# A change to a kernel

A Trainium2 kernel in raw Bass. Each change is traced through the code before it is run; then its result is given, and at the end why.

## The inputs

From the reference program:

~~~python
D_MODEL = 1024
BATCH = 1
SEQ = 1024
DEPTH = 2
DEC_BATCH = 1
DEC_SEQ = 64
PAST_LEN = 256
CHUNK = 64
HEAD_DIM = 64
D_MIX = D_MODEL
RMS_EPS = 1e-6
NEG_INF = -1e30
N_EVEN = (DEPTH + 1) // 2
N_ODD = DEPTH // 2
H_A = (D_MIX // 2) // HEAD_DIM
KVH_A = 2
G_A = H_A // KVH_A
WINDOW = 128
A_LEFT = WINDOW // CHUNK
A_KEEP = min(WINDOW, PAST_LEN)
T5_BUCKETS = 32
T5_MAX_DIST = 128
C_B = D_MIX // 2
H_B = C_B // HEAD_DIM
DECAY_LORA = 64
ICLR_LORA = 64
VRES_LORA = 32
GATE_LORA = 128
LNX_EPS = 64e-5
B_SPLITS = (C_B, DECAY_LORA, C_B, C_B, ICLR_LORA, GATE_LORA)
B_PROJ = sum(B_SPLITS)
H_C = (D_MIX // 2) // HEAD_DIM
C_LEFT = 8
C_KEEP = min(C_LEFT * CHUNK, PAST_LEN)
REL_CLIP = 128
C_D = D_MIX // 2
CONV_W = 31
LN_EPS = 1e-5
D_FF = -(-8 * D_MODEL // (3 * 256)) * 256
E_SPLITS = (H_A * HEAD_DIM, KVH_A * HEAD_DIM, KVH_A * HEAD_DIM, B_PROJ)
O_SPLITS = (H_C * HEAD_DIM, H_C * HEAD_DIM, H_C * HEAD_DIM, 2 * C_D)
E_IN = sum(E_SPLITS)
O_IN = sum(O_SPLITS)
~~~

The reference program's inputs, by name, type and shape:

~~~text
x_prompt: float32 [1, 1024, 1024]
x_sample: float32 [1, 64, 1024]
cache_a_k: float32 [1, 1, 128, 2, 64]
cache_a_v: float32 [1, 1, 128, 2, 64]
state_b_wkv: float32 [1, 1, 8, 64, 64]
state_b_shift: float32 [1, 1, 1792]
cache_c_k: float32 [1, 1, 256, 8, 64]
cache_c_v: float32 [1, 1, 256, 8, 64]
state_d_conv: float32 [1, 1, 30, 512]
norm_mix_g: float32 [2, 1024]
norm_ffn_g: float32 [2, 1024]
norm_final_g: float32 [1024]
t5_table: float32 [32, 8]
w_in_e: float32 [1, 1024, 2560]
w_out_e: float32 [1, 1024, 1024]
a_sink: float32 [1, 8]
b_mu: float32 [1, 1792]
b_w0: float32 [1, 512]
b_w2: float32 [1, 64, 512]
b_a0: float32 [1, 512]
b_a2: float32 [1, 64, 512]
b_g2: float32 [1, 128, 512]
b_kk: float32 [1, 512]
b_ka: float32 [1, 512]
b_rk: float32 [1, 8, 64]
b_lnx_w: float32 [1, 512]
b_lnx_b: float32 [1, 512]
b_v0: float32 [0, 512]
b_v1: float32 [0, 512, 32]
b_v2: float32 [0, 32, 512]
w_in_o: float32 [1, 1024, 2560]
w_out_o: float32 [1, 1024, 1024]
c_rel_table: float32 [1, 8, 257]
d_dw_w: float32 [1, 31, 512]
d_dw_b: float32 [1, 512]
d_ln_g: float32 [1, 512]
d_ln_b: float32 [1, 512]
ffn_w_gate: float32 [2, 1024, 2816]
ffn_w_up: float32 [2, 1024, 2816]
ffn_w_down: float32 [2, 2816, 1024]
~~~

## The kernel

This version passes the check below. Parts that the changes do not touch are left out, as marked.

~~~python
from contextlib import ExitStack
import numpy as np
import concourse.bass as bass
from concourse import mybir
F32 = mybir.dt.float32
F32R = mybir.dt.float32r
ACT = mybir.ActivationFunctionType
ALU = mybir.AluOpType
AX = mybir.AxisListType.X
ds = bass.ds
P = 128
D = 1024
KT = D // P
SEQ = 1024
DEC = 64
NT = SEQ + DEC
CHUNK = 64
HD = 64
PAIRS = 4
# ... lines 20 to 26 left out
PBW = 1 + SEQ + 1 + DEC
W1 = PBW - 1
G3 = W1 // 3
WP = W1 - DEC + P
BLOCKS = 9
WAVE = 3
SLOTS = 3
TURN_LAG, VALUE_LAG = 2, 3
# ... lines 35 to 40 left out
LN_EPS = 1e-5
# ... lines 42 to 44 left out
UW = 2 * (TAPS - 1) + NT
# ... lines 46 to 54 left out
class Chain:
# ... lines 56 to 65 left out
    def loop(self, start, end, per, body):
# ... lines 67 to 70 left out
        first = self.n
# ... lines 72 to 74 left out
        assert self.n - first == per, (self.n - first, per)
        self.extra = 0
        self.n = first + per * (end - start)
def trunk(nc, d):
    ctx = ExitStack()
    with ctx:
        def at(name, shape, offset, dt=F32):
            return nc.alloc_sbuf_tensor_at(name, shape, dt, offset=offset, align_bytes=4)
        def sem(name):
            return ctx.enter_context(nc.semaphore(name))
        tok = 4 * NT
        H0 = 16512
        TMP0 = H0 + 2 * KT * tok
        tmp_bytes = 2 * tok + 4 * 384 * (3 + 2 + 2)
        BIG0 = TMP0 + tmp_bytes
        big_bytes = 12 * tok + 4 * 4 * UW + 4 * tok
        WR0 = BIG0 + big_bytes
        CO0 = WR0 + 6 * 4 * D
        h_hi = at("h_hi", [P, KT, NT], H0, F32R)
        h_lo = at("h_lo", [P, KT, NT], H0 + KT * tok, F32R)
        sumsq = at("sumsq", [P, NT], TMP0)
        rstd = at("rstd", [P, NT], TMP0 + tok)
        o = TMP0 + 2 * tok
        gate_t = at("gate_t", [P, NG, 384], o)
        up_t = at("up_t", [P, 2, 384], o + 4608)
        hid_t = at("hid_t", [P, 2, 384], o + 7680)
        shift_t = at("shift_t", [P, 2, W1], o)
        sq_t = gate_t
        x = at("x", [P, KT, NT], BIG0)
        hid0 = BIG0 + 8 * 4 * PBW
        hid_hi = at("hid_hi", [P, HID, NT], hid0, F32R)
        hid_lo = at("hid_lo", [P, HID, NT], hid0 + HID * tok, F32R)
        pb = at("pb", [P, NPB, PBW], BIG0)
        akvq = at("akvq", [P, 6, NT], BIG0 + NPB * 4 * PBW)
        cproj = at("cproj", [P, 12, NT], BIG0)
        u_buf = at("u_buf", [P, 4, UW], BIG0 + 12 * tok)
        z_buf = at("z_buf", [P, 4, NT], BIG0 + 12 * tok + 16 * UW)
        w_raw = [at(f"w_raw{s}", [P, KT, P], WR0 + s * 4 * D) for s in range(2)]
        w_hi = [at(f"w_hi{s}", [P, KT, P], WR0 + (2 + s) * 4 * D, F32R) for s in range(2)]
        w_lo = [at(f"w_lo{s}", [P, KT, P], WR0 + (4 + s) * 4 * D, F32R) for s in range(2)]
        cursor = [CO0]
# ... lines 116 to 118 left out
        def const(name, shape):
            size = 4 * int(np.prod(shape[1:]))
            if cursor[0] < keep_out[1] and cursor[0] + size > keep_out[0]:
                cursor[0] = keep_out[1]
            t = at(name, shape, cursor[0])
            cursor[0] += size
            return t
        ident = const("ident", [P, P])
        flip = const("flip", [P, P])
        ones = const("ones", [P, P])
# ... lines 129 to 137 left out
        rw_par = const("rw_par", [P, PAIRS, 9])
        rw_eps = const("rw_eps", [P, 2])
        conv_par = const("conv_par", [P, 4, TAPS + 3])
        sink = const("sink", [P, 8])
        zc0 = cursor[0]
        zc = at("zc", [P, ZW], zc0)
        vec_sb = const("vec_sb", [P, VEC_A + VEC_C])
        assert cursor[0] <= nc.sbuf_usable_end, (cursor[0], nc.sbuf_usable_end)
        cursor[0] = H0
        wa2 = at("wa2", [P, PAIRS * P], TMP0)
        g2 = at("g2", [P, PAIRS * P], TMP0 + 4 * PAIRS * P)
        keep_out[:] = [TMP0, TMP0 + 8 * PAIRS * P]
# ... lines 150 to 153 left out
        spare0 = cursor[0]
# ... lines 155 to 157 left out
        spare_end = cursor[0]
        sa0 = cursor[0]
        sa = [const("sa0", [P, 2, WAVE, 6, CHUNK])]
        bt_level = const("bt_level", [P, LEVELS - 1, 2 * WAVE, CHUNK])
        y_mid = at("y_mid", [P, W1], sa0)
        y_var = at("y_var", [P, W1], sa0 + 4 * W1)
# ... lines 164 to 166 left out
        akv = [const("akv0", [P, 2, WAVE, HD]), at("akv1", [P, 2, WAVE, HD], zc0)]
        sa += [at("sa1", [P, 2, WAVE, 6, CHUNK], spare0)]
        tm1 = spare0 + 4 * 2 * WAVE * 6 * CHUNK
        tm += [[at(f"tm1{b}", [P, 4, P], tm1 + 16 * P * b if b < 2 else zc0 + 24 * HD) for b in range(WAVE)]]
        assert tm1 + 2 * 16 * P <= spare_end and 6 * HD + 4 * P <= VEC_A + VEC_C
        wz = const("wz", [P, 2, WAVE, 2, HD])
        r_eff = const("r_eff", [P, WAVE, 2, CHUNK])
        m_all = const("m_all", [P, 2 * WAVE, HD])
        m_diag0 = cursor[0]
        m_diag = const("m_diag", [P, 2 * WAVE, HD])
        h_all = const("h_all", [P, 2 * WAVE, HD])
        s_all = const("s_all", [P, 2 * WAVE + 1, HD])
        bk_hat = const("bk_hat", [P, 2, WAVE * P])
        decay_end = const("decay_end", [P, 2 * BLOCKS])
        centre = const("centre", [P, P])
        state_in = const("state_in", [P, PAIRS, HD])
        state_out = const("state_out", [P, 2, PAIRS, HD])
        assert cursor[0] <= BIG0 , (cursor[0], BIG0)
        keep_out[:] = [0, 0]
        def attention_memory(tag, nb, heads, cache_blocks, v_width, heads_k, pt_blocks, vt_slots):
            cursor[0] = H0
            cols = nb * P + heads
# ... lines 189 to 195 stand in the diff
            return m
        mem_a = attention_memory("a", 2, 1, 1, P, 1, 4, 1)
# ... lines 198 to 206 stand in the diff
        table_a = const("table_a", [P, 8])
        table_c = const("table_c", [P, 3, 8])
        sq_first = const("sq_first", [P, KT, NT])
        assert cursor[0] <= WR0, (cursor[0], WR0)
        PS = ctx.enter_context(nc.psum_tensor("PS", [P, 8, 512], F32))
        x_home = nc.dram_tensor("x_home", (P, KT, NT), F32, kind="Internal").ap()
        vec_rows = [nc.dram_tensor(f"vec_rows{i}", (8, P, n), F32, kind="Internal") for i, n in enumerate((VEC_A, VEC_C))]
        names = """first_sums first_squares gains_loaded consts_loaded w_loaded0 w_loaded1 w_hi_ready w_lo_ready product_done evac_done
            h_hi_ready h_lo_ready sq_done sum_done stat_done stat_read ms_ready rstd_ready gate_ready
            u_ready hid_ready hid_hi_ready hid_lo_ready dve_chain barrier stored x_saved y_ready
            vec_done vec_copied vec_stored
            rw_loaded low_mixed squashed low_done sg_ready cum_ready exp_ready ksq_ready
            kks_ready ss_done log_ready root_ready affine_ready ymid_ready rk_ready bonus_done hat_ready tm_done tm_ready ab_done sa_ready
            x_init bt_ready y_done ysb_ready xprod_done xadd akv_done akv_ready wz_done wz_ready reff_done
            r_ready mh_done mdiag_ready hbd_ready mbd_ready s_init s_done s_new yb_done y_stored mean_done
# ... lines 222 to 228 stand in the diff
        x_loaded = [sem(f"x_loaded{g}") for g in range(NG)]
        stages = [("w_e", 20, KT, 0), ("w_oe", 8, KT, 0)]
        for k0, kn in FFN_GROUPS:
            stages += [("w_gu0", 2 * kn, KT, 2 * k0), ("w_d0", 8, kn, k0)]
        stages += [("w_o", 20, KT, 0), ("w_oo", 8, KT, 0)]
# ... lines 234 to 239 left out
        S_IN = [0, 2 + 2 * len(FFN_GROUPS)]
        def stage_groups(layer):
            first = S_IN[layer] + 2
            return [(first + 2 * i, first + 2 * i + 1, k0, kn) for i, (k0, kn) in enumerate(FFN_GROUPS)]
# ... lines 244 to 248 left out
        def pe_tile(pe, n, slot, kn, hi, lo, before=None):
# ... lines 250 to 264 left out
        def pe_stage(pe, s, hi, lo, before=None, norm=None):
# ... lines 266 to 278 left out
        def pe_first(pe):
# ... lines 280 to 289 left out
            for bank, c0, cn in ((6, 0, 512), (7, 512, VEC_C - 512)):
                if bank == 7:
                    pe.wait_ge(sm["vec_copied"], 1)
                for k in range(3):
                    last = pe.matmul(PS[0:8, bank, 0:cn], table_c[:, k, :], pick_c[:, k, c0:c0 + cn],
# ... lines 295 to 298 left out
        def pe_stats(pe, norm):
            for g, (c0, cn) in enumerate(GROUPS):
# ... lines 301 to 307 left out
                pe.matmul(PS[:, 6 + n % 2, 0:cn], ones[:, :], (sumsq if norm else rstd)[:, c0:c0 + cn],
# ... lines 309 to 315 left out
        def sp_tile(sp, s, slot, i):
            name, _, kn, first = stages[s]
# ... lines 318 to 320 left out
            src = d[name][i + first, :, :, :] if not name.startswith("w_d") else d[name][i, :, first:first + kn, :]
            sp.dma_start(w_raw[slot][:, 0:kn, :], src).then_inc(w_loaded[slot], 16)
# ... lines 323 to 331 left out
        def act_hi(act, j, slot, base, kn):
# ... lines 333 to 335 left out
            act.activation(w_hi[slot][:, 0:kn, :], w_raw[slot][:, 0:kn, :], ACT.Copy).then_inc(sm["w_hi_ready"], 1)
        def act_stage(act, s, work=None, begun=False, turn=None):
# ... lines 338 to 346 left out
            for slot in range(2):
# ... lines 348 to 350 left out
                if slot and turn:
                    turn()
                if n < n_tiles:
                    act_hi(act, 0, slot, bases[s + 1], tiles_k[n])
        def act_turn(act, norm, h, s):
            def turn():
# ... lines 357 to 359 left out
            return turn
# ... lines 361 to 386 left out
        def act_h(act, norm, h, order):
            for i, g in order:
                c0, cn = GROUPS[g]
                wait_x(act, norm, i, g)
                act.activation(h_hi[:, ds(i, 1), c0:c0 + cn], x[:, ds(i, 1), c0:c0 + cn], ACT.Copy,
                               scale=gains[:, norm, ds(i, 1)]).then_inc(sm["h_hi_ready"], 1)
        def dve_h(dve, norm, h, order, first):
            for n, (i, g) in enumerate(order):
                c0, cn = GROUPS[g]
                dve.wait_ge(sm["h_hi_ready"], first + (n + 1))
# ... lines 397 to 414 left out
        def act_first(act):
            def part(g, first, end):
                act_h(act, 0, 0, [(i, g) for i in range(first, end)])
# ... lines 418 to 445 left out
        def act_rstd(act, norm):
# ... lines 447 to 449 left out
            for g, (c0, cn) in enumerate(GROUPS):
                act.wait_ge(sm["ms_ready"], norm * NG + g + 1)
                act.activation(rstd[:, c0:c0 + cn], rstd[:, c0:c0 + cn], ACT.Exp, scale=-0.5)\
# ... lines 453 to 598 left out
        def dve_residual(dve, s, after=None, turn=None):
# ... lines 600 to 631 left out
        def dve_concat(dve, layer, first):
            for n, (i, g) in enumerate(by_group):
                dve.wait_ge(sm["h_hi_ready"], first + n + 1)
# ... lines 635 to 659 left out
        def act_squash(act):
            def work(j, slot):
                if isinstance(j, int) and j == stages[0][1] // 2 - 1 and slot:
                    act.wait_ge(sm["low_mixed"], 1)
                    act.activation(pb[0:HD, 12, 1:PBW], pb[0:HD, 12, 1:PBW], ACT.Tanh).then_inc(sm["squashed"], 1)
                    act.activation(pb[:, 13, 1:PBW], pb[:, 13, 1:PBW], ACT.Sigmoid).then_inc(sm["squashed"], 1)
            return work
        def rwkv_act(act):
# ... lines 668 to 688 left out
            def rate_gate(p):
# ... lines 690 to 692 left out
                bank = 0 if p else 3
# ... lines 694 to 712 left out
            def main(p, f):
                if p is not None:
                    act.wait_ge(sm["log_ready"], 2 * p if p else 1)
                    act.activation(kk_[:, 0:W1], kk_[:, 0:W1], ACT.Exp, scale=-0.5).then_inc(sm["root_ready"], 1)
                    act.wait_ge(sm["cum_ready"], p + 1)
                    act.activation(pinv[:, 0:W1], kt_[:, 0:W1], ACT.Exp, scale=DECAY).then_inc(sm["exp_ready"], 1)
# ... lines 719 to 723 left out
                if p is not None:
                    act.activation(at_rt[:, 1, 0:W1], kt_[:, 0:W1], ACT.Exp, scale=-DECAY).then_inc(sm["exp_ready"], 1)
                if f is not None:
# ... lines 727 to 729 left out
                    act.wait_ge(sm["log_ready"], 2 * f + 3 if p is not None else 2 * PAIRS)
                    act.activation(y_var[:, :], y_var[:, :], ACT.Exp, scale=-0.5).then_inc(sm["vroot_ready"], 1)
            def phase(m, back, front):
# ... lines 733 to 744 left out
                if front is not None:
                    for blk in range(WAVE):
                        act.wait_ge(sm["tm_done"], 3 * qf + (blk + 1))
                        act.activation(tm[front % 2][blk][:, :, :], PS[:, TM_BANKS[blk], :].rearrange("p (a b) -> p a b", a=4),
                                       ACT.Copy).then_inc(sm["tm_ready"], 1)
# ... lines 750 to 752 left out
                if back is not None:
                    act.wait_ge(sm["mh_done"], qb + 1)
                    act.activation(h_all[:, :, :].rearrange("p (b a) c -> p b a c", a=2),
                                   PS[:, 4:6, WAVE * HD:2 * WAVE * HD].rearrange("p a (b c) -> p b a c", c=HD),
                                   ACT.Copy).then_inc(sm["hbd_ready"], 1)
# ... lines 758 to 765 left out
                act.activation(akv[front % 2][:, :, :, :].rearrange("p h b c -> p (h b c)"), PS[:, 1, 0:6 * HD],
                               ACT.Copy).then_inc(sm["akv_ready"], 1)
                for l in range(LEVELS - 1):
                    for h in range(2):
                        act.wait_ge(sm["y_done"], 10 * qf + (2 * l + h + 1))
                        act.activation(y_sb[:, h, :, :].rearrange("p b c -> p (b c)"),
                                       PS[:, 2 * h, 0:WAVE * CHUNK], ACT.Copy).then_inc(sm["ysb_ready"], 1)
# ... lines 773 to 775 left out
        def rwkv_pool(pool):
            pool.wait_ge(sm["gated"], 1)
            for m in range(PAIRS):
                for w in range(3):
# ... lines 780 to 783 left out
                    pool.tensor_tensor(m_diag[:, :, :], eye[:, :].unsqueeze(1).broadcast_to([P, 2 * WAVE, CHUNK]),
                                       decay_end[:, 2 * WAVE * w:2 * WAVE * (w + 1)].unsqueeze(2)
                                       .broadcast_to([P, 2 * WAVE, CHUNK]), ALU.mult).then_inc(sm["mdiag_ready"], 1)
        def rwkv_pe(pe):
# ... lines 788 to 794 left out
            def decay_low(p):
                spread(wa2[0:HD, p * P:(p + 1) * P], halves[0], low, 0).then_inc(sm["low_done"], 1)
            def rate_low(p):
                if p:
                    pe.wait_ge(sm["sg_ready"], 2 * p + 1)
                spread(wa2[HD:P, p * P:(p + 1) * P], halves[1], low, 0 if p else 3).then_inc(sm["low_done"], 1)
# ... lines 801 to 836 left out
            values = pb[:, :, :].rearrange("p a c -> p (a c)")
            def intra(w, b):
                bank = 2 if b % 2 == 0 else 0
# ... lines 840 to 951 left out
            def phase(m, back, front):
# ... lines 953 to 990 left out
                if front is None:
                    for c in range(steps):
                        state(m, back, c)
                        if c == 1 and m + 1 < PAIRS:
# ... lines 995 to 1011 left out
        def rwkv_dve(dve, chain):
# ... lines 1013 to 1016 left out
            dve.scalar_tensor_tensor(centre[:, :], head_ones[:, :], -1.0 / HD, ident[:, :], ALU.mult, ALU.add)
# ... lines 1018 to 1025 left out
            def scan(p, first, count):
                if first == 0:
                    dve.wait_ge(sm["sg_ready"], 2 * p + 1)
                for c in range(first, min(first + count, NC)):
                    c0 = c * CHUNK if c < SEQ // CHUNK else W1 - DEC
                    scanned[p] = chain.step(dve.tensor_tensor_scan(kt_[:, c0:c0 + CHUNK], ones[:, 0:CHUNK],
# ... lines 1032 to 1034 left out
            def main(p, f):
                if p is not None:
                    n = chain.step(dve.memset(kt_[:, SEQ:W1 - DEC], 0.0))
# ... lines 1038 to 1056 left out
                    dve.tensor_copy(decay_end[:, 0:nq].unsqueeze(2),
# ... lines 1058 to 1078 left out
            def hats(w):
                for blk, n, c0 in wave_runs(w):
                    ends = decay_end[:, 2 * (WAVE * w + blk):2 * (WAVE * w + blk + n)]
                    for i, src in enumerate((bt_, kt_)):
                        ins = dve.tensor_tensor(
                            bk_hat[:, i, blk * P:(blk + n) * P].rearrange("p (a c) -> p a c", c=CHUNK),
                            src[:, c0:c0 + n * P].rearrange("p (a c) -> p a c", c=CHUNK),
                            ends.unsqueeze(2).broadcast_to([P, 2 * n, CHUNK]), ALU.mult)
                ins.then_inc(sm["hat_ready"], 1)
            def phase(m, back, front):
# ... lines 1089 to 1091 left out
                def read_intra(b):
                    bank = 2 if b % 2 == 0 else 0
                    dve.wait_ge(sm["ab_done"], 3 * qf + (b + 1))
                    dve.tensor_tensor(s[:, :, b, :, :].rearrange("p h a c -> p h (a c)"),
                                      PS[:, bank:bank + 2, 0:6 * CHUNK],
                                      sa_mask[:, :, :].rearrange("p a c -> p (a c)").unsqueeze(1)
                                      .broadcast_to([P, 2, 6 * CHUNK]), ALU.mult).then_inc(sm["sa_ready"], 1)
                def bt_mask(l):
                    dve.tensor_tensor(bt_level[:, l, :, :], s[:, :, :, 5, :].rearrange("p h b c -> p (h b) c"),
                                      level_mask[:, l:l + 1, :].broadcast_to([P, 2 * WAVE, CHUNK]), ALU.mult)\
                        .then_inc(sm["bt_ready"], 1)
                def new_state(c):
                    dve.wait_ge(sm["s_done"], 17 * m + (6 * back + c + 1))
                    to = 2 * WAVE if back == 2 and c == 3 else c + 1
                    dve.tensor_tensor(s_all[:, to, :], PS[:, 4, 0:HD], h_all[:, c, :], ALU.add)\
# ... lines 1107 to 1134 left out
                if front is not None:
# ... lines 1136 to 1139 left out
                    eyes = eye[:, :].unsqueeze(1).broadcast_to([P, WAVE, CHUNK])
# ... lines 1141 to 1144 left out
                if back is not None:
# ... lines 1146 to 1148 left out
                    dve.tensor_tensor(m_all[:, :, :].rearrange("p (b a) c -> p b a c", a=2),
                                      PS[:, 4:6, 0:WAVE * HD].rearrange("p a (b c) -> p b a c", c=HD),
                                      m_diag[:, :, :].rearrange("p (b a) c -> p b a c", a=2), ALU.add)\
                       .then_inc(sm["mbd_ready"], 1)
                if front is None:
                    for c in range(steps):
                        new_state(c)
                        if m + 1 < PAIRS:
                            scan(m + 1, 3 * c, 3)
                    if m + 1 < PAIRS:
# ... lines 1159 to 1186 left out
        STEPS = PAIRS * BLOCKS
        QN = NT // 4
        MEAN_STEP, VAR_STEP, ROOT_STEP = 18, 27, 31
        def shape_of(cfg, b):
            if b < BLOCKS - 1:
                n = min(b + 1, cfg["nb"])
                return P, n, 0, n * P
            return DEC, 0, cfg["cache"], cfg["cache"] * P + DEC
        def key_blocks(cfg, b):
            rows, own, cached, width = shape_of(cfg, b)
            if own:
                return [(h, i, P) for h in range(2) for i in range(own)]
            return [(h, i, P) for h in range(2) for i in range(cached)] + [(h, cached, DEC) for h in range(2)]
        def turns_through(cfg, n):
            return sum((len(key_blocks(cfg, i % BLOCKS)) + 3) // 4 for i in range(n))
        def each_step(*parts):
            for t in range(STEPS + max(lag for _, lag in parts)):
                for part, lag in parts:
                    if 0 <= t - lag < STEPS:
                        part(t - lag)
        def att_pe(pe, cfg):
            mem, nb, se = cfg["mem"], cfg["nb"], cfg["sems"]
            if cfg["sink"]:
                for bank in range(4):
                    pe.matmul(PS[:, bank, nb * P:nb * P + 1], ident[:, :], x0_mask[:, 0:1], start=True, stop=True)
            def scores(n):
                m, b = divmod(n, BLOCKS)
                rows, own, cached, width = shape_of(cfg, b)
                if b == BLOCKS - 1 and m == 0:
                    pe.wait_ge(sm["cache_loaded"], cfg["caches"])
                if cfg["norm"]:
# ... lines 1218 to 1223 stand in the diff
                else:
                    parts = [(lambda h, c0, cn: cfg["k_cache"](m)[halves[h], c0:c0 + cn], 0, cached * P),
                             (lambda h, c0, cn: cfg["keys"](m)[halves[h], SEQ + c0:SEQ + c0 + cn], cached * P, DEC)]
                for src, to, count in parts:
                    for c0 in range(0, count, 512):
                        cn = min(512, count - c0)
                        for h in range(2):
                            col = cfg["score_bank"](n, h) * 512 + to + c0
# ... lines 1232 to 1237 stand in the diff
                                                (ln_t, VAR_STEP, sm["lnv_done"], sm["lnq_ready"])):
# ... lines 1239 to 1268 stand in the diff
                blocks = key_blocks(cfg, b)
                k = turns_through(cfg, n)
# ... lines 1271 to 1282 stand in the diff
                m, b = divmod(n, BLOCKS)
# ... lines 1284 to 1290 stand in the diff
                vt = mem["vt"][:, m % cfg["vt_slots"], :, :]
                for i in range(count):
                    for h in range(2):
                        at_block = [j for j, (bh, bi, _) in enumerate(blocks) if (bh, bi) == (h, i)][0]
                        keys = blocks[at_block][2]
                        if own:
                            v = vt[:, b + 1 - own + i, halves[h]]
                        elif i < cached:
                            v = cfg["v_cache"](m)[:, i, halves[h]]
                        else:
# ... lines 1301 to 1308 stand in the diff
            def exps(n):
                m, b = divmod(n, BLOCKS)
                rows, own, _, width = shape_of(cfg, b)
                first, end = cfg["soft_cols"](own, width)
                i = n % SLOTS
                for h in range(2):
                    act.wait_ge(se["max_ready"], 2 * n + h + 1)
                    act.activation(mem["s"][0:rows, i, h, first:end], mem["s"][0:rows, i, h, first:end], ACT.Exp,
                                   scale=-1.0, bias=st[0:rows, i, 0, h:h + 1], accum_out=st[0:rows, i, 1, h:h + 1])\
                       .then_inc(se["exp_done"], 1)
            def evac(n):
                b = n % BLOCKS
                rows = shape_of(cfg, b)[0]
                blocks = key_blocks(cfg, b)
                k = turns_through(cfg, n)
                for c0 in range(0, len(blocks), 4):
                    act.wait_ge(se["pt_done"], k + c0 // 4 + 1)
                    if c0 == 0 and n >= 2:
                        act.wait_ge(se["pv_done"], n - 1)
                    piece = blocks[c0:c0 + 4]
                    bank = 4 + (k + c0 // 4) % 3
                    for keys in (P, DEC):
                        own = [i for i, e in enumerate(piece) if e[2] == keys]
                        if own:
                            a, z = own[0], own[-1] + 1
                            ins = act.activation(mem["pt"][0:keys, n % 2, c0 + a:c0 + z, 0:rows],
# ... lines 1335 to 1340 stand in the diff
                if n == STEPS - 2:
                    ln_silu(act, range(1))
                if n == STEPS - 1:
# ... lines 1344 to 1353 stand in the diff
            def masks(m):
                dve.wait_ge(bias_loaded[m], cfg["biases"])
                two = cfg["bias"](m)
                dve.memset(two[0:HD, :, nb * P - CHUNK:nb * P], NEG)
                ins = dve.memset(two[HD:P, :, 0:CHUNK], NEG)
                if cfg["sink"]:
                    ins = dve.tensor_scalar(two[:, :, nb * P:nb * P + 1], sink[:, 2 * m:2 * m + 2].unsqueeze(2),
                                            HD ** 0.5, None, ALU.mult)
                ins.then_inc(sm["mask_ready"], 1)
            def soft_scores(n):
                m, b = divmod(n, BLOCKS)
                rows, own, cached, width = shape_of(cfg, b)
                i = n % SLOTS
                blocks = own if own else cached + 1
                bias0 = (nb - blocks) * P
                first, end = cfg["soft_cols"](own, width)
                if b == 0 and m == 0:
                    masks(0)
                if b == 0:
                    dve.wait_ge(sm["mask_ready"], cfg["masks"] + m + 1)
                if b == 4 and m + 1 < PAIRS:
                    masks(m + 1)
                dve.wait_ge(se["sc_done"], n + 1)
                if n >= SLOTS:
                    dve.wait_ge(se["pt_done"], turns_through(cfg, n - SLOTS + 1))
                for h in range(2):
                    bank = cfg["score_bank"](n, h)
                    dve.tensor_tensor_reduce(
                        mem["s"][0:rows, i, h, first:end],
                        PS[0:rows, bank:bank + 2, :].rearrange("p a c -> p (a c)")[:, first:end],
                        cfg["bias"](m)[0:rows, h, cfg["bias_col"](bias0, first):cfg["bias_col"](bias0, first) + end - first],
                        -HD ** -0.5, 3e38, ALU.add, ALU.min, st[0:rows, i, 0, h:h + 1]).then_inc(se["max_ready"], 1)
                if cfg["norm"]:
                    norm_read(n)
            def norm_read(n):
                g = n - MEAN_STEP
# ... lines 1390 to 1402 stand in the diff
                    taps(2 if n % BLOCKS in (0, 1, 2, 8) else 1)
                    if ROOT_STEP < n <= ROOT_STEP + 4:
                        i = n - ROOT_STEP - 1
# ... lines 1406 to 1434 stand in the diff
            def run(count, tiles=PAIRS):
                for _ in range(count):
                    if state["next"] == len(TAP_LIST) or TAP_LIST[state["next"]][0] >= tiles:
                        return
                    m, t = TAP_LIST[state["next"]]
# ... lines 1440 to 1449 left out
                    elif t < TAPS - 1:
                        ins = dve.scalar_tensor_tensor(zc[:, :], u_buf[:, m, t:t + ZW], weight, zc[:, :],
                                                       ALU.mult, ALU.add)
                    else:
                        for a, b, z0 in ((0, SEQ, 0), (ZW - DEC, ZW, SEQ)):
                            ins = dve.scalar_tensor_tensor(z_buf[:, m, z0:z0 + b - a], u_buf[:, m, t + a:t + b], weight,
                                                           zc[:, a:b], ALU.mult, ALU.add)
                    state["last"] = chain.step(ins)
                    if state["next"] == len(TAP_LIST):
# ... lines 1459 to 1469 stand in the diff
            act.wait_ge(sm["lnz_ready"], 1)
            act.activation(ln_r[:, :], ln_r[:, :], ACT.Exp, scale=-0.5).then_inc(sm["lnz_ready"], 1)
        def ln_silu(act, tiles):
            for i in tiles:
# ... lines 1474 to 1481 stand in the diff
                     bias=lambda m: mem_a["bias"][:, 2 * m:2 * m + 2, :] if m else bias_first_a[:, :, :],
# ... lines 1483 to 1490 stand in the diff
                     keys=lambda m: cproj[:, m, :], k_cache=lambda m: mem_c["k_cache"][:, m, :],
                     q=lambda m: cproj[:, 8 + m, :], v=lambda m: cproj[:, 4 + m, :],
                     v_cache=lambda m: mem_c["v_cache"][:, :, m * P:(m + 1) * P])
        block = ctx.enter_context(nc.Block())
        @block.sync
        def _(sp):
# ... lines 1497 to 1502 left out
            for name, t in (("ones", ones), ("pick_a", pick_a), ("pick_c", pick_c), ("table_a", table_a),
                            ("table_c", table_c), ("mu", mu), ("shift_in", shift_in), ("rw_par", rw_par),
                            ("ident", ident), ("flip", flip), ("head_ones", head_ones), ("sa_mask", sa_mask),
                            ("level_mask", level_mask), ("eye", eye), ("x0_mask", x0_mask), ("conv_par", conv_par), ("sink", sink),
# ... lines 1507 to 1509 left out
            assert n_const == N_CONST
            for i in range(2, 20):
                sp_tile(sp, 0, i % 2, i)
                if i >= 4:
                    if i == 4:
                        sp.wait_ge(sm["vec_copied"], 3)
                    which, hd = divmod(i - 4, 8)
                    c0, cn = ((0, VEC_A), (VEC_A, VEC_C))[which]
                    sp.dma_start(vec_rows[which].ap()[hd:hd + 1, :, :],
                                 vec_sb[hd:hd + 1, c0:c0 + cn].unsqueeze(1).broadcast_to([1, P, cn]))\
# ... lines 1520 to 1524 left out
            sp.dma_start(d["out_akv"], akvq[:, 0:2, NT - 192:NT]).then_inc(sm["stored"], 16)
            def load_bias(m, to, which, nb, length):
                src = bass.AP(tensor=vec_rows[which], offset=2 * m * P * length + P - 1,
                              ap=[[length - 1, P], [P * length, 2], [1, nb * P]])
                sp.dma_start(to, src).then_inc(bias_loaded[m], 16)
            sp.wait_ge(sm["mbd_ready"], 3 * PAIRS)
            sp.wait_ge(sm["s_new"], 17 * PAIRS)
# ... lines 1532 to 1536 left out
            def attention_loads(mem, which, nb, length, kc, vc):
                for m in range(PAIRS):
                    if m:
                        load_bias(m, mem["bias"][:, 2 * m:2 * m + 2, 0:nb * P], which, nb, length)
                    if m == 0:
                        sp.dma_start(mem["k_cache"][:, :, :], d[kc]).then_inc(sm["cache_loaded"], 16)
                        sp.dma_start(mem["v_cache"][:, :, :], d[vc]).then_inc(sm["cache_loaded"], 16)
            attention_loads(mem_a, 0, 2, VEC_A, "a_kc", "a_vc")
# ... lines 1545 to 1561 left out
            attention_loads(mem_c, 1, 5, VEC_C, "c_kc", "c_vc")
            sp.dma_start(d["out_ckv"], cproj[:, 0:8, 512:NT]).then_inc(sm["stored"], 16)
# ... lines 1564 to 1578 left out
        def _(pe):
# ... lines 1580 to 1583 left out
            att_pe(pe, cfg_a)
# ... lines 1585 to 1592 left out
            att_pe(pe, cfg_c)
# ... lines 1594 to 1600 left out
        def _(act):
# ... lines 1602 to 1610 left out
            att_act(act, cfg_a)
            sync_all("act", act)
            act_concat(act, 0)
            act_stage(act, 1, turn=act_turn(act, 1, 2, 1))
# ... lines 1615 to 1642 left out
            att_act(act, cfg_c)
            sync_all("act", act)
            act_concat(act, 1)
            act_stage(act, S_IN[1] + 1, turn=act_turn(act, 3, 5, S_IN[1] + 1))
# ... lines 1647 to 1649 left out
        def _(pool):
            def squares(norm):
                return lambda j, slot: pool_sq(pool, norm, 2 * j + slot)
            pool_lo(pool, 0, 0, KT)
            pool_lo(pool, 1, 1, KT)
            pool.wait_ge(sm["consts_loaded"], N_CONST)
            pool_stage(pool, 0)
# ... lines 1657 to 1662 stand in the diff
            for n, (sg, sd, k0, kn) in enumerate(groups0):
                pool_hidden(pool, sg, 0, k0, kn)
                last = n == len(groups0) - 1
                if last:
                    pool_sq_start(pool, 2)
# ... lines 1668 to 1674 stand in the diff
            for n, (sg, sd, k0, kn) in enumerate(groups1):
                pool_hidden(pool, sg, 1, k0, kn)
                last = n == len(groups1) - 1
                if last:
                    pool_sq_start(pool, 4)
                pool_stage(pool, sd, squares(4) if last else None)
        @block.vector
        def _(dve):
# ... lines 1683 to 1692 left out
            att_dve(dve, cfg_a)
# ... lines 1694 to 1697 left out
            dve_residual(dve, 1, turn=dve_turn(dve, 1, 2))
# ... lines 1699 to 1711 left out
            att_dve(dve, cfg_c, taps)
# ... lines 1713 to 1716 left out
            dve_residual(dve, S_IN[1] + 1, turn=dve_turn(dve, 3, 5))
# ... lines 1718 to 1729 left out
def shape_constants():
    i = np.arange(P)
    s, t = i[:, None], i[None, :]
    c = {"ident": np.eye(P), "flip": np.eye(P)[::-1], "ones": np.ones((P, P)), "head_ones": s // HD == t // HD}
    s, t = i[:, None] % CHUNK, i[None, :CHUNK]
    before, upto = s < t, s <= t
# ... lines 1736 to 1743 left out
    nb = 16
    exact = nb // 2
    n = np.abs(rel)
    nf = np.maximum(n, exact).astype(np.float32)
    large = exact + (np.log(nf / exact) / np.log(128 / exact) * (nb - exact)).astype(np.int32)
    bucket = np.where(rel > 0, nb, 0) + np.where(n < exact, n, np.minimum(large, nb - 1))
# ... lines 1750 to 1757 left out
def lay_out(a):
    f = {}
    cols = rwkv_columns()
    heads = np.concatenate([np.arange(h * HD, (h + 1) * HD) for h in HEAD_ORDER])
# ... lines 1762 to 1779 left out
    f["rw_par"] = np.stack([v.reshape(PAIRS, P).T for v in par], 2)
    par = list(a["d_dw_w"][0]) + [a["d_dw_b"][0], a["d_ln_g"][0], a["d_ln_b"][0]]
    f["conv_par"] = np.stack([v.reshape(4, P).T for v in par], 2)
    f["sink"] = np.broadcast_to(a["a_sink"][0][HEAD_ORDER], (P, 8))
# ... lines 1784 to 1791 left out
    f["state_in"] = a["state_b_wkv"][0, 0].reshape(PAIRS, 2, HD, HD).transpose(1, 3, 0, 2).reshape(P, PAIRS, HD)
# ... lines 1793 to 1799 left out
OUTPUTS = {"out_y": (P, KT, NT), "out_akv": (P, 2, 192), "out_state": (P, 2, PAIRS, HD), "out_shift": (P, 2, NPB),
           "out_ckv": (P, 8, 576), "out_conv": (P, 4, 2, TAPS - 1)}
def kernel(**inputs):
# ... lines 1803 to 1809 left out
    for name, shape in OUTPUTS.items():
# ... lines 1811 to 1816 left out
    akv = [r["out_akv"][:, i].T.reshape(192, 2, HD) for i in range(2)]
    ckv = [token_major(r["out_ckv"][:, 4 * i:4 * i + 4]).reshape(576, 8, HD) for i in range(2)]
    wkv = r["out_state"].reshape(2, HD, 2, PAIRS, HD).transpose(2, 3, 0, 4, 1).reshape(2, 8, HD, HD)
# ... lines 1820 to 1827 left out
~~~

## The check

Each version is built for the chip and then run in the instruction-level simulator with its race detector on. The run must end, and the outputs must be finite and agree with the reference within bounds. A version can fail by a data race, a semaphore race, a deadlock, NaN or inf, wrong values, a read of memory that it has not written, or a refusal by the build. The simulator fills memory that was never written with NaN and refuses most reads of bytes that still belong to an earlier tile. The race detector takes semaphore waits and drains, with what follows from them, as order. Queue order serves between TensorE's matmuls and transposes, except in the row-tile case below; on another engine it does not order a compute instruction's write after an earlier compute instruction's read, whatever the distance. It also counts as data races, when nothing orders them, two engines on one PSUM bank and 32-partition quadrant, reads included; two matmuls from different row tiles of one tiling mode into one bank and quadrant; and two Pool instructions in which different Q7 cores both read or both write the same 16 partitions, the cores being counted from each operand's start partition. A wait on an engine's compute instruction covers its earlier compute instructions. Most reads of SBUF or PSUM bytes last written under another tensor's name are refused, padding included.

## Change 1, to the kernel above

~~~diff
--- before.py
+++ after.py
@@ -189,7 +189,7 @@
             m = {}
             for name, shape in [("s", [P, SLOTS, 2, cols]), ("bias", [P, 8, cols]), ("vt", [P, vt_slots, BLOCKS, P]),
                                 ("k_cache", [P, heads_k, cache_blocks * P]), ("v_cache", [P, cache_blocks, v_width]),
-                                ("pt", [P, 2, pt_blocks, P]), ("diag", [P, SLOTS, 2, P]),
+                                ("pt", [P, 2, pt_blocks, P]), ("share", [P, 2, 2, HD]), ("scale", [P, P]),
                                 ("stat", [P, SLOTS, 3, 2])]:
                 m[name] = const(f"{tag}_{name}", shape)
             assert cursor[0] <= BIG0, (cursor[0], BIG0)
@@ -198,9 +198,9 @@
         mem_c = attention_memory("c", 5, 0, 2, 4 * P, 4, 10, 2)
         bias_first = at("c_bias_first", [P, 2, 5 * P], o)
         bias_first_a = at("a_bias_first", [P, 2, 2 * P + 1], m_diag0)
-        ln_t = const("ln_t", [P, 4, NT])
-        ln_r = const("ln_r", [P, NT])
-        assert cursor[0] <= BIG0, (cursor[0], BIG0)
+        ln_r = at("ln_r", [P, NT], BIG0 - tok)
+        ln_t = at("ln_t", [P, 4, NT], BIG0 - 5 * tok)
+        assert cursor[0] <= BIG0 - 5 * tok and o + 4 * 2 * 5 * P <= BIG0 - tok
         cursor[0] = hid0
         pick_a = const("pick_a", [P, VEC_A])
         pick_c = const("pick_c", [P, 3, VEC_C])
@@ -222,7 +222,7 @@
             yc_ready var_done vroot_ready zg_done gated state_ready
             cache_loaded mask_ready u_edge cstate_loaded lnm_done z_ready lnc_ready lnv_done lnr_ready lnq_ready lnz_ready silu_ready""".split()
         sm = {n: sem(n) for n in names}
-        at_names = "zero_col vtr_done vt_ready sc_done max_ready exp_done inv_ready diag_ready pt_done pt_ev pv_done o_ev"
+        at_names = "vt_ready sc_done max_ready exp_done inv_ready share_ready pt_done pt_ev pv_done scale_ready o_ev"
         at_sems = [{n: sem(f"{tag}_{n}") for n in at_names.split()} for tag in "ac"]
         bias_loaded = [sem(f"bias_loaded{m}") for m in range(PAIRS)]
         w_loaded = [sm["w_loaded0"], sm["w_loaded1"]]
@@ -1218,6 +1218,7 @@
                     norm_sums(n)
                 if n >= cfg["score_sets"]:
                     pe.wait_ge(se["max_ready"], 2 * (n - cfg["score_sets"]) + 2)
+                    pe.wait_ge(se["vt_ready"], min(n - cfg["score_sets"] + 1, cfg["v_turns"]))
                 if own:
                     parts = [(lambda h, c0, cn: cfg["keys"](m)[halves[h], (b + 1 - own) * P + c0:(b + 1 - own) * P + c0 + cn],
                               cfg["first_col"](own), width)]
@@ -1232,6 +1233,9 @@
                             last = pe.matmul(PS[0:rows, col // 512, col % 512:col % 512 + cn],
                                              cfg["q"](m)[halves[h], b * P:b * P + rows], src(h, c0, cn),
                                              start=True, stop=True)
+                if n < cfg["v_turns"]:
+                    bank, c0 = cfg["v_turn"](n)
+                    last = pe.transpose(PS[0:rows, bank, c0:c0 + P], cfg["v"](m)[:, b * P:b * P + rows], ident[:, :])
                 last.then_inc(se["sc_done"], 1)
             def norm_sums(n):
                 for src, first, done, ready in ((z_buf, MEAN_STEP, sm["lnm_done"], None),
@@ -1239,30 +1243,20 @@
                     g = n - first
                     if not 0 <= g <= 4:
                         continue
-                    if g > 1:
-                        pe.wait_ge(sm["lnc_ready"] if ready is None else sm["lnr_ready"], g if g == 4 else g - 1)
+                    if g:
+                        pe.wait_ge(sm["lnc_ready"] if ready is None else sm["lnr_ready"], g)
                     if g == 4:
                         continue
                     pe.wait_ge(se["max_ready"], 2 * n)
+                    pe.wait_ge(se["vt_ready"], n)
                     if ready is None:
                         pe.wait_ge(sm["z_ready"], 1)
                     else:
                         pe.wait_ge(ready, g + 1)
                     for i in range(4):
-                        last = pe.matmul(PS[:, 1 + 2 * (g % 2), P:P + QN], ones[:, :], src[:, i, g * QN:(g + 1) * QN],
+                        last = pe.matmul(PS[:, 1, P:P + QN], ones[:, :], src[:, i, g * QN:(g + 1) * QN],
                                          start=i == 0, stop=i == 3)
                     last.then_inc(done, 1)
-            def turn_v(n):
-                m, b = divmod(n, BLOCKS)
-                if cfg["shared_v"] and m:
-                    return
-                rows = P if b < BLOCKS - 1 else DEC
-                if n >= VALUE_LAG + 1:
-                    pe.wait_ge(se["o_ev"], n - VALUE_LAG)
-                elif n:
-                    pe.wait_ge(se["vt_ready"], n)
-                pe.transpose(PS[0:rows, 7, 0:P], cfg["v"](m)[:, b * P:b * P + rows], ident[:, :])\
-                  .then_inc(se["vtr_done"], 1)
             def turn(n):
                 m, b = divmod(n, BLOCKS)
                 rows = shape_of(cfg, b)[0]
@@ -1271,12 +1265,12 @@
                 first = cfg["first_col"](shape_of(cfg, b)[1])
                 for i, (h, kb, keys) in enumerate(blocks):
                     if i == 0 or h != blocks[i - 1][0]:
-                        pe.wait_ge(se["diag_ready"], 2 * n + h + 1)
+                        pe.wait_ge(se["exp_done"], 2 * n + h + 1)
                     if i % 4 == 0 and k + i // 4 >= 3:
                         pe.wait_ge(se["pt_ev"], k + i // 4 - 2)
-                    last = pe.matmul(PS[0:keys, 4 + (k + i // 4) % 3, (i % 4) * P:(i % 4) * P + rows],
-                                     mem["s"][0:rows, n % SLOTS, h, first + kb * P:first + kb * P + keys],
-                                     mem["diag"][0:rows, n % SLOTS, h, 0:rows], start=True, stop=True)
+                    last = pe.transpose(PS[0:keys, 4 + (k + i // 4) % 3, (i % 4) * P:(i % 4) * P + rows],
+                                        mem["s"][0:rows, n % SLOTS, h, first + kb * P:first + kb * P + keys],
+                                        ident[0:rows, 0:rows])
                     if i % 4 == 3 or i == len(blocks) - 1:
                         last.then_inc(se["pt_done"], 1)
             def values(n):
@@ -1284,7 +1278,7 @@
                 rows, own, cached, width = shape_of(cfg, b)
                 blocks = key_blocks(cfg, b)
                 pe.wait_ge(se["pt_ev"], turns_through(cfg, n + 1))
-                pe.wait_ge(se["vt_ready"], min(n + VALUE_LAG + 1, cfg["v_turns"]))
+                pe.wait_ge(se["vt_ready"], min(n + 1, cfg["v_turns"]))
                 if n:
                     pe.wait_ge(se["o_ev"], n)
                 count = len(blocks) // 2
@@ -1301,8 +1295,10 @@
                             v = vt[0:DEC, BLOCKS - 1, halves[h]]
                         last = pe.matmul(PS[halves[h], 7, 0:rows], v, mem["pt"][0:keys, n % 2, at_block, 0:rows],
                                          start=i == 0, stop=i == count - 1, skip_group_check=True)
-                last.then_inc(se["pv_done"], 1)
-            each_step((scores, 0), (turn_v, 0), (turn, TURN_LAG), (values, VALUE_LAG))
+                pe.wait_ge(se["share_ready"], n + 1)
+                pe.transpose(PS[:, 7, P:P + rows], mem["share"][0:rows, n % 2, :, :].rearrange("p h d -> p (h d)"),
+                             ident[0:rows, 0:rows]).then_inc(se["pv_done"], 1)
+            each_step((scores, 0), (turn, TURN_LAG), (values, VALUE_LAG))
         def att_act(act, cfg):
             mem, se = cfg["mem"], cfg["sems"]
             st = mem["stat"]
@@ -1335,6 +1331,10 @@
                                                  PS[0:keys, bank, a * P:z * P]
                                                  .rearrange("p (a c) -> p a c", c=P)[:, :, 0:rows], ACT.Copy)
                     ins.then_inc(se["pt_ev"], 1)
+            def scale(n):
+                rows = shape_of(cfg, n % BLOCKS)[0]
+                act.wait_ge(se["pv_done"], n + 1)
+                act.activation(mem["scale"][:, 0:rows], PS[:, 7, P:P + rows], ACT.Copy).then_inc(se["scale_ready"], 1)
             def norm(n):
                 if n == ROOT_STEP:
                     ln_root(act)
@@ -1344,10 +1344,10 @@
                     ln_silu(act, range(1, 4))
             if cfg["norm"]:
                 act.activation(ln_r[:, 0:1], ident[:, 0:1], ACT.Exp)
-                each_step((exps, 0), (evac, TURN_LAG), (lambda n: norm(n) if n == ROOT_STEP else None, 0),
+                each_step((exps, 0), (evac, TURN_LAG), (scale, VALUE_LAG), (lambda n: norm(n) if n == ROOT_STEP else None, 0),
                           (lambda n: norm(n) if n != ROOT_STEP else None, TURN_LAG))
             else:
-                each_step((exps, 0), (evac, TURN_LAG))
+                each_step((exps, 0), (evac, TURN_LAG), (scale, VALUE_LAG))
         def att_dve(dve, cfg, taps=None):
             mem, nb, se = cfg["mem"], cfg["nb"], cfg["sems"]
             st = mem["stat"]
@@ -1390,13 +1390,12 @@
                 if 0 <= g < 4:
                     dve.wait_ge(sm["lnm_done"], g + 1)
                     z = z_buf[:, :, g * QN:(g + 1) * QN]
-                    bank = 1 + 2 * (g % 2)
-                    dve.scalar_tensor_tensor(z, PS[:, bank:bank + 1, P:P + QN].broadcast_to([P, 4, QN]), -1.0 / 512, z,
+                    dve.scalar_tensor_tensor(z, PS[:, 1:2, P:P + QN].broadcast_to([P, 4, QN]), -1.0 / 512, z,
                                              ALU.mult, ALU.add).then_inc(sm["lnc_ready"], 1)
                 g = n - VAR_STEP
                 if 0 <= g < 4:
                     dve.wait_ge(sm["lnv_done"], g + 1)
-                    dve.tensor_scalar(ln_r[:, g * QN:(g + 1) * QN], PS[:, 1 + 2 * (g % 2), P:P + QN], 1.0 / 512, LN_EPS,
+                    dve.tensor_scalar(ln_r[:, g * QN:(g + 1) * QN], PS[:, 1, P:P + QN], 1.0 / 512, LN_EPS,
                                       ALU.mult, ALU.add).then_inc(sm["lnr_ready"], 1)
             def more_taps(n):
                 if cfg["norm"]:
@@ -1406,29 +1405,29 @@
                         dve.wait_ge(sm["lnz_ready"], 2)
                         dve.tensor_tensor(z_buf[:, i, :], z_buf[:, i, :], ln_r[:, :], ALU.mult)\
                            .then_inc(sm["lnc_ready"], 1)
-            def diagonal(n):
+            def shares(n):
                 rows = shape_of(cfg, n % BLOCKS)[0]
                 i = n % SLOTS
                 dve.wait_ge(se["exp_done"], 2 * n + 2)
+                if n >= SLOTS:
+                    dve.wait_ge(se["share_ready"], n - SLOTS + 1)
                 dve.reciprocal(st[0:rows, i, 2, :], st[0:rows, i, 1, :]).then_inc(se["inv_ready"], 1)
-                dve.wait_ge(se["inv_ready"], n + 1)
-                for h in range(2):
-                    dve.tensor_scalar(mem["diag"][0:rows, i, h, 0:rows], ident[0:rows, 0:rows],
-                                      st[0:rows, i, 2, h:h + 1], None, ALU.mult).then_inc(se["diag_ready"], 1)
             def stage_v(n):
                 m, b = divmod(n, BLOCKS)
-                if cfg["shared_v"] and m:
+                if n >= cfg["v_turns"]:
                     return
                 rows = P if b < BLOCKS - 1 else DEC
-                dve.wait_ge(se["vtr_done"], n + 1)
-                dve.tensor_copy(mem["vt"][0:rows, m % cfg["vt_slots"], b, :], PS[0:rows, 7, 0:P])\
+                bank, c0 = cfg["v_turn"](n)
+                dve.wait_ge(se["sc_done"], n + 1)
+                dve.tensor_copy(mem["vt"][0:rows, m % cfg["vt_slots"], b, :], PS[0:rows, bank, c0:c0 + P])\
                    .then_inc(se["vt_ready"], 1)
             def out(n):
                 m, b = divmod(n, BLOCKS)
                 rows = shape_of(cfg, b)[0]
-                dve.wait_ge(se["pv_done"], n + 1)
-                dve.tensor_copy(cfg["q"](m)[:, b * P:b * P + rows], PS[:, 7, 0:rows]).then_inc(se["o_ev"], 1)
-            each_step((stage_v, 0), (soft_scores, 0), (diagonal, 1), (out, VALUE_LAG), (more_taps, 0))
+                dve.wait_ge(se["scale_ready"], n + 1)
+                dve.tensor_tensor(cfg["q"](m)[:, b * P:b * P + rows], PS[:, 7, 0:rows], mem["scale"][:, 0:rows],
+                                  ALU.mult).then_inc(se["o_ev"], 1)
+            each_step((soft_scores, 0), (stage_v, 0), (shares, 1), (more_taps, 0), (out, VALUE_LAG))
         TAP_LIST = [(m, t) for m in range(PAIRS) for t in range(TAPS)]
         def conv_taps(dve, chain):
             state = {"next": 0, "last": None}
@@ -1459,11 +1458,23 @@
                         chain.wait(state["last"])
                         dve.memset(hid_t[:, 1, 383:384], 0.0).then_inc(sm["z_ready"], 1)
             return run
-        def ln_pool(pool):
-            for g in range(4):
-                pool.wait_ge(sm["lnc_ready"], g + 1)
-                z = z_buf[:, :, g * QN:(g + 1) * QN]
-                pool.tensor_tensor(ln_t[:, :, g * QN:(g + 1) * QN], z, z, ALU.mult).then_inc(sm["lnq_ready"], 1)
+        def att_pool(pool, cfg):
+            mem, se = cfg["mem"], cfg["sems"]
+            def share(n):
+                rows = shape_of(cfg, n % BLOCKS)[0]
+                pool.wait_ge(se["inv_ready"], n + 1)
+                if n >= 2:
+                    pool.wait_ge(se["pv_done"], n - 1)
+                pool.tensor_copy(mem["share"][0:rows, n % 2, :, :],
+                                 mem["stat"][0:rows, n % SLOTS, 2, :].unsqueeze(2).broadcast_to([rows, 2, HD]))\
+                    .then_inc(se["share_ready"], 1)
+            def norm_squares(n):
+                g = n - MEAN_STEP
+                if cfg["norm"] and 0 <= g < 4:
+                    pool.wait_ge(sm["lnc_ready"], g + 1)
+                    z = z_buf[:, :, g * QN:(g + 1) * QN]
+                    pool.tensor_tensor(ln_t[:, :, g * QN:(g + 1) * QN], z, z, ALU.mult).then_inc(sm["lnq_ready"], 1)
+            each_step((share, 0), (norm_squares, 0))
         def ln_root(act):
             act.wait_ge(sm["lnr_ready"], 4)
             act.activation(ln_r[:, :], ln_r[:, :], ACT.Ln).then_inc(sm["lnz_ready"], 1)
@@ -1474,8 +1485,8 @@
                 act.wait_ge(sm["lnc_ready"], 4 + i + 1)
                 act.activation(z_buf[:, i, :], z_buf[:, i, :], ACT.Silu, scale=conv_par[:, i, TAPS + 1:TAPS + 2],
                                bias=conv_par[:, i, TAPS + 2:TAPS + 3]).then_inc(sm["silu_ready"], 1)
-        cfg_a = dict(nb=2, cache=1, mem=mem_a, sems=at_sems[0], sink=True, norm=False, caches=32, biases=16, masks=0, shared_v=True, vt_slots=1,
-                     v_turns=BLOCKS, score_sets=2, score_bank=lambda n, h: 2 * (n % 2) + h,
+        cfg_a = dict(nb=2, cache=1, mem=mem_a, sems=at_sems[0], sink=True, norm=False, caches=32, biases=16, masks=0, vt_slots=1,
+                     v_turns=BLOCKS, v_turn=lambda n: (2 * (n % 2) + 1, 3 * P), score_sets=2, score_bank=lambda n, h: 2 * (n % 2) + h,
                      first_col=lambda own: P if own == 1 else 0,
                      soft_cols=lambda own, width: (P if own == 1 else 0, 2 * P + 1),
                      bias_col=lambda bias0, first: first,
@@ -1483,8 +1494,8 @@
                      keys=lambda m: akvq[:, 0, :], k_cache=lambda m: mem_a["k_cache"][:, 0, :],
                      q=lambda m: akvq[:, 2 + m, :], v=lambda m: akvq[:, 1, :],
                      v_cache=lambda m: mem_a["v_cache"][:, :, :])
-        cfg_c = dict(nb=5, cache=2, mem=mem_c, sems=at_sems[1], sink=False, norm=True, caches=64, biases=32, masks=PAIRS, shared_v=False, vt_slots=2,
-                     v_turns=STEPS, score_sets=1, score_bank=lambda n, h: 2 * h,
+        cfg_c = dict(nb=5, cache=2, mem=mem_c, sems=at_sems[1], sink=False, norm=True, caches=64, biases=32, masks=PAIRS, vt_slots=2,
+                     v_turns=STEPS, v_turn=lambda n: (3, P), score_sets=1, score_bank=lambda n, h: 2 * h,
                      first_col=lambda own: 0, soft_cols=lambda own, width: (0, width),
                      bias_col=lambda bias0, first: bias0,
                      bias=lambda m: mem_c["bias"][:, 2 * m:2 * m + 2, :] if m else bias_first[:, :, :],
@@ -1657,6 +1668,7 @@
             sync_all("pool", pool)
             rwkv_pool(pool)
             sync_all("pool", pool)
+            att_pool(pool, cfg_a)
             sync_all("pool", pool)
             pool_sq_start(pool, 1)
             pool_stage(pool, 1, squares(1))
@@ -1668,7 +1680,7 @@
                 pool_stage(pool, sd, squares(2) if last else None)
             pool_stage(pool, S_IN[1])
             sync_all("pool", pool)
-            ln_pool(pool)
+            att_pool(pool, cfg_c)
             sync_all("pool", pool)
             pool_sq_start(pool, 3)
             pool_stage(pool, S_IN[1] + 1, squares(3))
~~~

### Trace

1. Hunks in order.
 - `attention_memory`: `diag` [P,3,2,P] is replaced by `share` [P,2,2,HD] and `scale` [P,P].
 - `ln_r` moves to `BIG0 - tok` and `ln_t` to `BIG0 - 5*tok`, with a new assert.
 - Semaphores: `zero_col`, `vtr_done`, `diag_ready` go; `share_ready`, `scale_ready` come.
 - `scores`: new `vt_ready` wait, and the V transpose moves in from bank 7 (a: bank 1 or 3, columns 384:512; c: bank 3, columns 128:256).
 - `norm_sums`: bank 1 only, waits from g=1, plus `vt_ready`. `turn_v` goes.
 - `turn`: transposes unnormalised `s`.
 - `values`: `vt_ready` count n+1, plus a share transpose into bank 7, columns 128 onward.
 - ACT: `scale(n)`.
 - DVE: `norm_read` uses bank 1; `shares`, `stage_v`, `out` and the part order change.
 - Pool: `att_pool` replaces `ln_pool` and also runs for cfg_a. The cfgs gain `v_turn` and lose `shared_v`.

2. Space. tok = 4352. BIG0 = 16512 + 69632 + 8704 + 10752 = 105600, and o = 94848. mem_c in floats: s 3840, bias 5120, vt 2304, k_cache 1024, v_cache 1024, pt 2560, share 256, scale 128, stat 18, which is 16274, or 65096 bytes. The cursor is 81608. `BIG0 - 5*tok` = 83840, so the first assert holds by 2232 bytes. o + 5120 = 99968 against 101248, so the second holds. mem_a shrinks.

3. Overlaps. `ln_t` covers 83840..101248, so it lies over `bias_first` at 94848..99968. Can a live bias be overwritten? `bias_first` is used only for m=0, n ≤ 8. Pool writes `ln_t` only after `wait_ge(sm["lnc_ready"], g + 1)`, raised by DVE in step 18, after those reads. Closed.
 `ln_r` now ends at 105600 and shares its last column with `hid_t[:, 1, 383:384]`, which DVE memsets for `z_ready`. PE waits for `z_ready` in step 18; column 1087 is written by DVE in step 30, after `lnm_done` and `lnv_done` waits. ACT then reads bytes last written as `ln_r`. No later print of `hid_t` falls inside attention.

4. PSUM columns, cfg_a. Scores use 0:257, with the sink at 256; V uses 384:512 of bank 1 for even n and 3 for odd n. Nothing overlaps, and a transpose clearing bits leaves the sink data alone. In cfg_c head 1 reaches bank 3 columns 0:128 and V takes 128:256. The norm sums take bank 1 columns 128:400 while head 0 has 0:128. Disjoint.

5. Bank conflicts around V. PE raises `sc_done` after the transpose when `n < cfg["v_turns"]`. DVE `soft_scores(n)` and then `stage_v(n)` wait for n+1. In c, PE `scores(1)` waits max_ready 2 and vt_ready 1; `scores(18)` waits 36 and 18; `scores(35)` waits 70 and 35. In a, `scores(2)` waits 2 and 1, `scores(10)` waits 18 and min(9,9), and `scores(35)` waits 68 and 9. Both DVE reads precede reuse of the banks.

6. Norm sums with one bank. Step 18, g=0: waits max_ready 36, vt_ready 18, z_ready. Step 19: lnc_ready 1, so DVE's bank 1 read of step 18 is over. Step 22: lnc_ready 4, then continue to the scores. The variance steps 27..31 do the same with `lnr_ready`. DVE `norm_read(n)` follows `soft_scores(n)`, which already waited for every `scores(n)` write. Could `scores(n+1)` write bank 1 under that read? Its `norm_sums` wait comes first and names exactly that read.

7. Row tiles. Scores of head 1 come from partitions 64:128 (K=64), and the V transpose with K=128 follows into the same bank. Those are different tiling modes, so the one-mode clause is not met. Decode turn, values and share transposes with K=64 all start at partition 0. In bank 7, therefore, no second row tile appears. Score heads use separate banks.

8. Bank 7. `values(n)` waits `o_ev` n, accumulates two heads in separate quadrants, then transposes share into columns 128.. after both groups have ended, so clearing bits harms nothing. ACT `scale(n)` waits pv_done n+1. DVE `out(n)` waits scale_ready n+1. PE `values(n+1)` waits o_ev n+1. ACT's read, DVE's read and PE's next write form one chain.
 The single `scale` buffer: ACT's next write waits pv_done n+2, which stands behind o_ev n+1, so `out(n)` has read it.

9. `share` and `stat`. Pool `share(n)` waits inv_ready n+1 and, from n=2, pv_done n-1. For n=2 that is values(0), whose transpose read slot 0; for n=35 it is values(33). DVE's reciprocal into the stat slot at n=3 waits share_ready 1, so Pool has read slot 0. ACT writes index 1 of the slot only after max_ready of step n, behind DVE's shares(n-3). Pool operands all start at partition 0, so cores never cross, and both are in SBUF.

10. `s`, `pt`, `vt`. `soft_scores(3)` waits pt_done through turn(0), and turn waits exp_done. `evac(n)` waits pv_done n-1, now raised by a later TensorE instruction that covers the value matmuls. In c, `vt` slot 0 is rewritten at n=18 after sc_done 19; PE issued values(8) in step 11, long before scores(18). `values(n)` reads V blocks no later than b, or 8 for decode, so vt_ready n+1 is enough.

11. Values. `s` is exponentiated with bias of the row minimum, so it stays at most 1. Share, transposed from [rows,(h d)], gives row 64h+d the reciprocal of head h per query, matching `halves[h]`. The product equals the former diagonal scaling. `out` has one PSUM and one SBUF input, which the Trainium skill's PSUM page allows ("PSUM — Partial Sum Buffer" permits one PSUM tensor input). For rows=64 every buffer is read only in the 64 rows or columns written.

12. Deadlock. At t: PE scores(t) needs DVE t-1; turn(t-2) needs ACT exps(t-2); values(t-3) needs evac(t-3) at ACT t-1, Pool share(t-3) from DVE t-2, and out(t-4) at DVE t-1. That out needs scale(t-4), which needs values(t-4) at PE t-1. All point backwards. Does `more_taps` before `out` close a loop? At t=32 DVE waits lnz_ready 2; ACT gives it at t=31 after evac(29) and scale(28). Scale(28) needs values(28) at PE t=31, with o_ev 28 from out(27) at DVE t=30. That is already past. Pool's `norm_squares(18)` needs DVE step 18 only, and share(18) before it needs DVE t=19, which needs nothing from the squares.

13. Removed names. All printed uses of `vtr_done`, `diag_ready`, `shared_v` and `ln_pool` vanish. Left-out lines, SP's among them, cannot be checked. The semaphore total falls by two.

14. Weighing. No step left a fault. The riskiest new access is DVE/ACT/PE sharing of bank 7 with the second transpose; `pe.wait_ge(se["o_ev"], n)` together with `dve.wait_ge(se["scale_ready"], n + 1)` closes it. The hidden lines keep some doubt. The forecast is that the version passes.

Verdict before the run: it passes the check (chance of passing: 84 in 100).

### Result

The version passed the check. It also gave the right result on a Trainium2 chip.

## Why change 1 passed

A near version failed with a data race:

~~~text
RaceCondition: Single-core race (core 0)
READ(c_bias_first_142) without proper synchronization with prior op WRITE(ln_r_145) which is Activation instruction #811, but this READ is only synchronized with Activation instructions through #810.
Prior Instruction I-15632 : ACT Activation wait:S[barrier]>=16 out=[dt.float32@ln_r_145_set:[[1088, 128], [1, 1]]] in=[dt.float32@ident_71_set:[[128, 128], [1, 1]], 0, 1, 0] func=ActivationFunctionType.Exp 
[cut]
~~~

From that version to this one:

~~~diff
--- before.py
+++ after.py
@@ -199,7 +199,7 @@
         bias_first = at("c_bias_first", [P, 2, 5 * P], o)
         bias_first_a = at("a_bias_first", [P, 2, 2 * P + 1], m_diag0)
-        ln_t = const("ln_t", [P, 4, NT])
-        ln_r = const("ln_r", [P, NT])
-        assert cursor[0] <= BIG0, (cursor[0], BIG0)
+        ln_r = at("ln_r", [P, NT], BIG0 - tok)
+        ln_t = at("ln_t", [P, 4, NT], BIG0 - 5 * tok)
+        assert cursor[0] <= BIG0 - 5 * tok and o + 4 * 2 * 5 * P <= BIG0 - tok
         cursor[0] = hid0
         pick_a = const("pick_a", [P, VEC_A])
~~~

The easiest place to break was the first write of `ln_r`. In `att_act`, `act.activation(ln_r[:, 0:1], ident[:, 0:1], ACT.Exp)` runs before any step, while DVE still needs `bias_first`, which lies at 94848..99968.

The starting kernel was safe by size. With `diag`, the cursor after `mem_c` was 83144, so `const` put `ln_t` at 83144..100552 and `ln_r` from 100552, past the bias. Replacing `diag` (768 floats) by `share` and `scale` (384) pulls the cursor to 81608. The near version kept the `const` calls, so `ln_r` began at 99016, inside `bias_first`. Its message names that pair: a READ of `c_bias_first` against the ACT Exp write of `ln_r` from `ident`.

The passing version has `ln_r = at("ln_r", [P, NT], BIG0 - tok)`, starting at 101248, and asserts `o + 4 * 2 * 5 * P <= BIG0 - tok`, that is 99968 <= 101248. `ln_t` still covers the bias, but Pool writes it only after `lnc_ready`, raised in step 18, past the last `bias_first` read at step 8. The deciding rule, that no other engine may write bytes a pending read needs without a wait, comes from the message and the check's text.

The trace in hindsight. The forecast was right. Steps 2 and 3 decided it: step 2 computed 99968 against 101248, which is the line that keeps `ln_r` off the bias. The gap is that step 3 closed `ln_t` and the last column of `ln_r`, but never traced the priming Exp on `ln_r[:, 0:1]`, nor saw that the smaller `mem_c` moves the old placement onto the bias. Step 14 named bank 7 as the riskiest place instead. Step 13 rested on left-out lines; the pass settles that doubt, as it does the doubts on banks and deadlock for the simulator, and the chip run gave the right result.

To carry over. When a change shrinks a buffer ahead of others placed by a running cursor, recompute every later offset against the tensors laid over that region, and find the earliest write of each moved tensor, table-priming writes included.
